# A change to a kernel

A Trainium2 kernel in Tile. Each change is traced through the code before it is run; then its result is given, and at the end why.

## The inputs

From the reference program:

~~~python
D_MODEL = 1024
BATCH = 1
SEQ = 1024
DEPTH = 1
HEAD_DIM = 64
N_ATTN_HEADS = 8
N_DELTA_HEADS = 8
ATTN_WIDTH = N_ATTN_HEADS * HEAD_DIM
DELTA_WIDTH = N_DELTA_HEADS * HEAD_DIM
MIX_WIDTH = ATTN_WIDTH + DELTA_WIDTH
DILATED_BRANCHES = ((128, 1), (512, 4), (2048, 16))
PAD_UNIT = 2048
N_BUCKETS = 32
MAX_DISTANCE = 2048
CONV_WIDTH = 4
CHUNK = 64
D_FF = (8 * D_MODEL + 3 * 256 - 1) // (3 * 256) * 256
IN_WIDTH = 3 * ATTN_WIDTH + 4 * DELTA_WIDTH + 2 * N_DELTA_HEADS
EPS = 1e-6
NEG_INF = -1e30
kernel_name = 'hybrid_dilated_attn_gated_deltanet_block'
_drawn_inputs = setup_inputs
def setup_inputs(seed: int = 0) -> dict:
    key = jax.random.key(seed)
    ks = jax.random.split(key, 20)
    f32 = jnp.float32
    def nrm(k, shape, scale):
        return jax.random.normal(k, shape, f32) * scale
    dt = jnp.exp(jax.random.uniform(ks[9], (DEPTH, N_DELTA_HEADS), f32,
                                    minval=math.log(1e-3), maxval=math.log(1e-1)))
    return {
        'x': nrm(ks[0], (BATCH, SEQ, D_MODEL), 1.0),
        'c': nrm(ks[1], (BATCH, D_MODEL), 1.0),
        'w_ada': nrm(ks[2], (DEPTH, D_MODEL, 6 * D_MODEL), 0.5 * D_MODEL ** -0.5),
        'b_ada': nrm(ks[3], (DEPTH, 6 * D_MODEL), 0.02),
        'norm_attn_g': 1.0 + nrm(ks[4], (DEPTH, D_MODEL), 0.05),
        'w_in': nrm(ks[5], (DEPTH, D_MODEL, IN_WIDTH), D_MODEL ** -0.5),
        'rel_bias': nrm(ks[6], (N_BUCKETS, N_ATTN_HEADS), 0.5),
        'conv_w': nrm(ks[7], (DEPTH, CONV_WIDTH, 3 * DELTA_WIDTH), CONV_WIDTH ** -0.5),
        'a_log': jnp.log(jax.random.uniform(ks[8], (DEPTH, N_DELTA_HEADS), f32, minval=1.0, maxval=16.0)),
        'dt_bias': dt + jnp.log(-jnp.expm1(-dt)),
        'delta_norm_g': 1.0 + nrm(ks[10], (DEPTH, HEAD_DIM), 0.05),
        'w_out': nrm(ks[11], (DEPTH, MIX_WIDTH, D_MODEL), MIX_WIDTH ** -0.5),
        'norm_ffn_g': 1.0 + nrm(ks[12], (DEPTH, D_MODEL), 0.05),
        'w_gate': nrm(ks[13], (DEPTH, D_MODEL, D_FF), D_MODEL ** -0.5),
        'w_up': nrm(ks[14], (DEPTH, D_MODEL, D_FF), D_MODEL ** -0.5),
        'w_down': nrm(ks[15], (DEPTH, D_FF, D_MODEL), D_FF ** -0.5),
        'final_norm_g': 1.0 + nrm(ks[16], (D_MODEL,), 0.05),
    }
def setup_inputs(seed=0):
    import zlib
    import numpy as np
    out = dict(_drawn_inputs(seed))
    spreads = {}
    factors = {'b_ada': 2.762,
     'norm_attn_g': 4.117,
     'rel_bias': 3.551,
     'delta_norm_g': 7.742,
     'norm_ffn_g': 4.118}
    for name, (base, spread) in spreads.items():
        noise = np.random.default_rng([zlib.crc32(name.encode()), seed]).standard_normal(out[name].shape)
        drawn = base * np.exp(spread * noise) if base else spread * noise
        out[name] = __import__('jax').numpy.asarray(drawn.astype(out[name].dtype))
    for name, factor in factors.items():
        out[name] = (out[name] * factor).astype(out[name].dtype)
    return out
~~~

## The kernel

This version passes the check below. Parts that the changes do not touch are left out, as marked.

~~~python
import math
from contextlib import ExitStack
import numpy as np
import concourse.bass as bass
import concourse.tile as tile
from concourse import mybir
from concourse.masks import make_identity
F32 = mybir.dt.float32
F32R = mybir.dt.float32r
AF = mybir.ActivationFunctionType
ALU = mybir.AluOpType
AX = mybir.AxisListType
PSUM = bass.MemoryType.PSUM
DRAM = bass.MemoryType.DRAM
P = 128
T = 1024
D = 1024
KT = D // P
TB = T // P
HALF = 512
FT = 22
SKEW = 4
TCB = 2
MODS = 2.0
EARLY = 1
EPS = 1e-6
BIG = 1e30
WSLOT = 544
def build(tc, I, out):
# ... lines 30 to 32 left out
    def pool(name, side="left", bufs=1, space=None):
        st = ExitStack()
        kw = {} if space is None else {"space": space}
        p = st.enter_context(
            tc.tile_pool(name=name, bufs=bufs, side=side, reuse_waits="tile", **kw)
        )
        return p, st
    cp = op(tc.tile_pool(name="cp", bufs=1))
    dr = op(tc.tile_pool(name="dr", bufs=1, space=DRAM))
    def const(shape, name, dt=F32):
        return cp.tile(shape, dt, name=name, tag=name)
    def urgent():
        return tc.high_priority(offset=6000)
# ... lines 46 to 60 left out
    def small(name, shape, src):
        t = const(shape, name)
        nc.sync.dma_start(t, src)
        return t
# ... lines 65 to 69 left out
    hh = [ph.tile([P, T], F32R, name=f"hh{k}", tag=f"hh{k}") for k in range(KT)]
    hl = [ph.tile([P, T], F32R, name=f"hl{k}", tag=f"hl{k}") for k in range(KT)]
    pg, spg = pool("pg", space=PSUM)
    def psb(name, tag, bufs):
        return pg.tile([P, HALF], F32, name=name, tag=tag, bufs=bufs)
    def gbank(name):
        return psb(name, "g", 2)
    def sbank(name):
        return psb(name, "s", 2)
    def tbank(name):
        return psb(name, "t", 2)
    def abank(name):
        return psb(name, "a", 1)
    def ybank(name):
        return psb(name, "y", 1)
    def start(name, tag, shape=None, dt=F32):
        n = {"xp": 2, "qk": 4, "lu": 5, "o": 2, "VN": 2, "R": 1, "tc": 2}.get(tag, 2)
        return pd.tile(shape or [P, T], dt, name=name, tag=tag, bufs=n)
    acc = start("acc", "kd")
    sqs = [start(f"sq{i}", "qd") for i in range(2)]
    ca = start("ca", "kt")
    nc.sync.dma_start(ca, I["c"].to_broadcast([P, D]))
# ... lines 92 to 98 left out
    def mod_load(i):
        was[i] = start(f"wa{i}", "qk")
        nc.sync.dma_start(was[i], I["wadaT"][i * P : (i + 1) * P])
    def mod_tile(i):
        if i not in was:
            mod_load(i)
        wa = was.pop(i)
        nc.vector.tensor_tensor_reduce(
            out=wa, in0=wa, in1=ca, scale=1.0, scalar=bada[:, i : i + 1],
            op0=ALU.mult, op1=ALU.add, accum_out=mod[:, i : i + 1],
        )
    def spread(ps, cols, name, tile_):
        n = cols.shape[1]
        parts = []
        for i in range(2):
            c = cp.tile([P, 4], F32R, name=f"sc{i}_{name}", tag=f"spc{i}", bufs=2)[:, 0:n]
# ... lines 115 to 126 left out
    def wsplit(src, n, name, eng=None, hurry=True):
        raw = wp.tile([P, slot], F32, name=f"wr_{name}", tag="wr", bufs=3)
        hi = wp.tile([P, slot], F32R, name=f"wh_{name}", tag="wh", bufs=5)
        lo = wp.tile([P, slot], F32R, name=f"wl_{name}", tag="wl", bufs=5)
        with urgent() if hurry else ExitStack():
            nc.sync.dma_start(raw[:, :n], src)
            nc.scalar.copy(hi[:, :n], raw[:, :n])
            (eng or nc.gpsimd).tensor_tensor(
                out=lo[:, :n], in0=raw[:, :n], in1=hi[:, :n].bitcast(F32), op=ALU.subtract
            )
        return hi, lo
    first = [b(f"f{j}") for j, b in enumerate([gbank] * 2 + [sbank] * 2 + [tbank] * 2 + [abank, ybank])]
    ws = {}
    def first_mm(bank, k):
        hf, j = bank // 4, bank % 4
        cs, w0 = slice(hf * HALF, (hf + 1) * HALF), slice(j * P, (j + 1) * P)
        for n_, (a, b) in enumerate(((ws[k][0], hh), (ws[k][1], hh), (ws[k][0], hl))):
            nc.tensor.matmul(
                first[bank], a[:, w0], b[k][:, cs], start=(k == 0 and n_ == 0), stop=(k == KT - 1 and n_ == 2)
            )
    wf = [start(f"wf{j}", ("dt", "xp")[j // 2], [P, 2, HALF]) for j in range(3)]
    wf = [wf[k // 2][:, k % 2] for k in range(5)]
    wf += [wp.tile([P, WSLOT], F32, name=f"wf{k}", tag="wr", bufs=3)[:, 0:HALF] for k in range(5, 8)]
    xts = [start(f"xt{k}", "lu" if k < 5 else ("vb" if k < 7 else "kd")) for k in range(KT)]
    def x_load(k):
        if k >= AHEAD:
            nc.vector.tensor_copy(xts[k][:, 0:1], G1[:, k - AHEAD : k - AHEAD + 1])
        nc.sync.dma_start(xts[k], I["xT"][k * P : (k + 1) * P])
    def w_load(k):
        nc.sync.dma_start(wf[k], I["wfirst"][k])
    AHEAD = 3
    def loads(k):
        mod_load(8 + k)
        x_load(k)
        w_load(k)
        if k > 0:
            mod_load(k - 1)
# ... lines 164 to 166 left out
    def shift(k):
        mod_tile(k)
        wr = wf[k]
        if k == 0:
            nc.vector.tensor_scalar(out=bacc, in0=wr, scalar1=mod[:, 0:1], scalar2=None, op0=ALU.mult)
        else:
            nc.vector.scalar_tensor_tensor(
                out=bacc, in0=wr, scalar=mod[:, k : k + 1], in1=bacc, op0=ALU.mult, op1=ALU.add
            )
    def square(k):
        sq = acc if k == 0 else sqs[k % 2]
        nc.scalar.activation(sq, xts[k], AF.Square)
        if k > 0:
            nc.gpsimd.tensor_tensor(out=acc, in0=acc, in1=sq, op=ALU.add)
    for k in range(KT):
        if k + 2 < KT:
# ... lines 183 to 186 left out
        hi = wp.tile([P, WSLOT], F32R, name=f"wh_f{k}", tag="wh", bufs=5)
        lo = wp.tile([P, WSLOT], F32R, name=f"wl_f{k}", tag="wl", bufs=5)
# ... lines 189 to 192 left out
        nc.vector.scalar_tensor_tensor(
            out=G1[:, k : k + 1], in0=mod[:, 8 + k : 9 + k], scalar=1.0, in1=ga[:, k : k + 1],
            op0=ALU.add, op1=ALU.mult,
        )
        for hf in range(2):
# ... lines 198 to 212 left out
    def first_end(bank):
        for k in range(KT - 3, KT):
            first_mm(bank, k)
        if bank < 2:
            for i in range(2):
                t = start(f"fr{bank}_{i}", ("o", "cs")[bank], [P, 256])
                nc.scalar.copy(t, first[bank][:, 256 * i : 256 * i + 256])
                raw.append(t)
# ... lines 221 to 231 left out
    for hf in range(2):
        if hf == 1:
            ps = gbank("rsb")
        for i in range(2):
            b = 4 * hf + 2 * i
            cs = slice(256 * i, 256 * i + 256)
            spread(ps[:, cs], r8[:, b : b + 2], f"n1_{b}", lambda n, j: start(n, ("VN", "R")[j], [P, 2, P], F32R))
            nc.scalar.copy(rs[:, b * P : b * P + 256], ps[:, cs])
    chain.__exit__(None, None, None)
# ... lines 241 to 247 left out
    R_d = dr.tile([8, 1152], F32, name="R_d")
    Rb_d = dr.tile([8, P, 1152], F32, name="Rb_d")
    for c0, c1 in ((0, 256), (256, 512), (512, 1024)):
        cs = slice(c0, c1)
        for k in range(KT):
            xt = xts[k]
            if k % 3 < 2:
# ... lines 255 to 258 left out
                nc.vector.scalar_tensor_tensor(
                    out=hl[k][:, cs], in0=xt[:, cs], scalar=mod[:, k : k + 1], in1=hh[k][:, cs].bitcast(F32),
                    op0=ALU.add, op1=ALU.subtract,
                )
            else:
# ... lines 264 to 272 left out
    for j in range(4):
# ... lines 274 to 283 left out
        nc.gpsimd.tensor_scalar(
            out=xp, in0=xp, scalar1=1.0, scalar2=fb[:, j : j + 1], op0=ALU.mult, op1=ALU.add
        )
        xps.append(xp)
# ... lines 288 to 293 left out
    class _:
        qk = dr.tile([8, P, T], F32, name="qk_d")
        va = dr.tile([TB, P, 512], F32, name="va_d")
        zg = dr.tile([2, TB, P, 256], F32, name="zg_d")
        G = dr.tile([64, P], F32, name="G_d")
        bp = dr.tile([2, 32, P], F32, name="bp_d")
        lt = dr.tile([2, P, 1024], F32, name="lt_d")
        tn = dr.tile([2, P, 1024], F32, name="tn_d")
        yd = dr.tile([6, P, T], F32, name="yd_d")
        cv = dr.tile([4, P, T], F32, name="cv_d")
        pj = dr.tile([6, P, T], F32, name="pj_d")
        R = Rb_d
        x2 = dr.tile([KT, P, T], F32, name="x2_d")
        xp = dr.tile([KT, P, T], F32, name="xp_d")
    def conv(ci, xp, dst):
        nc.scalar.activation(dst, xp, AF.Copy, scale=cw[:, ci, 3:4])
        for s_ in range(1, 4):
            nc.vector.scalar_tensor_tensor(
                out=dst[:, s_:T], in0=xp[:, 0 : T - s_], scalar=cw[:, ci, 3 - s_ : 4 - s_], in1=dst[:, s_:T],
                op0=ALU.mult, op1=ALU.add,
            )
        nc.scalar.activation(dst, dst, AF.Silu)
    kd, qd = {}, {}
    def gemm(ps, slabs, mh, ml, cs):
        n = len(slabs) * 4 * 3
        i = 0
        for (wh, wl), k0 in slabs:
            for k4 in range(4):
                w0 = slice(k4 * P, (k4 + 1) * P)
                for a, b in ((wh, mh), (wh, ml), (wl, mh)):
                    nc.tensor.matmul(ps, a[:, w0], b[k0 + k4][:, cs], start=(i == 0), stop=(i == n - 1))
                    i += 1
                yield 0.64
    def proj_d(col, name, evac):
        slabs = [(wsplit(I["wd"][col, s], 512, f"{name}_{s}"), 4 * s) for s in range(2)]
        for hf in range(2):
            ps = gbank(f"g_{name}_{hf}")
            yield from gemm(ps, slabs, hh, hl, slice(hf * HALF, (hf + 1) * HALF))
            evac(hf, ps)
    def proj_t(src, n, name, evac):
        slabs = [wsplit(src[s], 2 * n, f"{name}_{s}") for s in range(4)]
        for tb in range(TB):
            ps = gbank(f"g_{name}_{tb}")
            ts_ = slice(tb * P, (tb + 1) * P)
            i = 0
            for k in range(KT):
                wh, wl = slabs[k // 2]
                w0 = slice((k % 2) * n, (k % 2) * n + n)
                for a, b in ((hh, wh), (hl, wh), (hh, wl)):
                    nc.tensor.matmul(ps[:, :n], a[k][:, ts_], b[:, w0], start=(i == 0), stop=(i == 23))
                    i += 1
                yield 0.32
            evac(tb, ps)
    def run(gen):
        for _w in gen:
            pass
# ... lines 350 to 352 left out
    for j in range(5):
        n = min(256, 1152 - 256 * j)
        tbl = pd.tile([33, 256], F32, name=f"tbl{j}", tag="cs", bufs=2)
# ... lines 356 to 358 left out
        Rs = pd.tile([8, 256], F32, name=f"Rs{j}", tag="o", bufs=2)
# ... lines 360 to 364 left out
    def z_evac(g):
        n = 272 if g == 0 else 256
        def f(tb, ps):
            zt = pv.tile([P, 256], F32, name=f"zt{g}_{tb}", tag="zt", bufs=2)
            with urgent():
                nc.scalar.activation(zt, ps[:, 0:256], AF.Silu)
                if g == 0:
                    nc.scalar.copy(
                        ba[:, :, :, tb, :], ps[:, 256:272].rearrange("p (w g h) -> p w g h", w=2, g=2)
                    )
            nc.gpsimd.tensor_tensor(
                out=zt.rearrange("p (h d) -> p h d", h=4),
                in0=zt.rearrange("p (h d) -> p h d", h=4),
                in1=ngh.unsqueeze(1).to_broadcast([P, 4, 64]), op=ALU.mult,
            )
            nc.sync.dma_start(_.zg[g, tb], zt)
        return f
    run(proj_t(I["wz0"], 272, "z0", z_evac(0)))
    def c64(name):
        return const([P, 64], name)
# ... lines 385 to 388 left out
    def per_head(v):
        return v.rearrange("p (g h) -> p g h", g=2).unsqueeze(2).to_broadcast([P, 2, 8, 4])
    def v4(t):
        return t.rearrange("p (g n h) -> p g n h", g=2, n=8)
    nc.scalar.activation(t1, bl, AF.Tanh, scale=0.5)
    nc.vector.tensor_scalar(out=beta, in0=t1, scalar1=1.0, scalar2=0.5, op0=ALU.add, op1=ALU.mult)
    nc.scalar.activation(nalog, nalog, AF.Exp)
    for g in range(2):
        nc.vector.tensor_tensor(
            out=v4(t1)[:, g], in0=ba[:, 1, g], in1=dtb[:, 4 * g : 4 * g + 4].unsqueeze(1).to_broadcast([P, 8, 4]), op=ALU.add
        )
    nc.vector.scalar_tensor_tensor(out=t2, in0=t1, scalar=-1.0, in1=t1, op0=ALU.mult, op1=ALU.max)
    nc.scalar.activation(t2, t2, AF.Exp, scale=-1.0)
    nc.scalar.activation(t2, t2, AF.Ln, bias=ones[:, 0:1])
    nc.vector.scalar_tensor_tensor(out=t2, in0=t1, scalar=0.0, in1=t2, op0=ALU.max, op1=ALU.add)
    for g in range(2):
        nc.vector.tensor_tensor(
# ... lines 406 to 418 left out
    GT = pd.tile([64, P], F32, name="GT", tag="nbpT", bufs=1)
    nc.vector.tensor_copy(GT, ps[:64, 0:P])
    nc.sync.dma_start(_.G, GT)
    S = [[const([P, P], f"S{q}_{i}") for i in range(3)] for q in range(2)]
# ... lines 423 to 425 left out
    def bc(v, n):
        return v.unsqueeze(len(v.shape)).to_broadcast(list(v.shape) + [n])
    def delta_rows(g):
        dts = []
        for hl_ in range(4):
            dt_ = pd.tile([P, 8, P], F32, name=f"dt{g}_{hl_}", tag="lu", bufs=5)
# ... lines 432 to 444 left out
    def delta_norms(g):
        n = {}
        for name in ("rk", "eq", "nbp", "nbg", "kds", "lr"):
            n[name] = pd.tile([P, 8, 4], F32, name=f"{name}{g}", tag=name, bufs=2)
        return n
    def delta_turn(g, kind, q, src, norms=None, keep=False):
        hp = 2 * g + q
        if keep:
            ktt = pd.tile([P, 8, P], F32, name=f"kt{hp}", tag="kt", bufs=2)
        for hf in range(2):
# ... lines 455 to 460 left out
            if norms:
                sq = pd.tile([P, HALF], F32, name=f"sq{kind}{hp}_{hf}", tag="tm", bufs=1)
# ... lines 463 to 465 left out
            if norms:
                nc.vector.tensor_reduce(
                    out=norms["rk" if kind == "k" else "eq"][:, ns, 2 * q : 2 * q + 2],
                    in_=sq.rearrange("p (n e d) -> p n e d", n=4, e=2), axis=AX.X, op=ALU.add,
                )
        return ktt if keep else None
    def delta_prep(g, st, norms, kt, lts):
        rk, eq, nbp, nbg, kds, lr = (norms[k] for k in ("rk", "eq", "nbp", "nbg", "kds", "lr"))
        gs = slice(32 * g, 32 * g + 32)
        def g3(t):
            return t[:, gs].rearrange("p (n h) -> p n h", n=8)
# ... lines 477 to 484 left out
        nc.vector.tensor_scalar(
            out=eqf, in0=eqf, scalar1=EPS, scalar2=64 * EPS, op0=ALU.add, op1=ALU.mult
        )
        nc.vector.scalar_tensor_tensor(
# ... lines 489 to 494 left out
        nbpT = pd.tile([32, P], F32, name=f"nbpT{g}", tag="nbpT", bufs=1)
# ... lines 496 to 498 left out
        for hl_ in range(4):
# ... lines 500 to 503 left out
            qk = pd.tile([P, 8, P], F32, name=f"qk{g}_{hl_}", tag="qk", bufs=4)
            for dst, mov, wh in ((qk, qd[hp], "q"), (lt, kd[hp], "k")):
                for hf in range(2):
                    ps = sbank(f"kk{g}_{hl_}_{hf}_{wh}")
                    for j in range(4):
                        n = 4 * hf + j
                        nc.tensor.matmul(
                            ps[:, j * P : (j + 1) * P], kd[hp][rows, n * P : (n + 1) * P],
                            mov[rows, n * P : (n + 1) * P], start=True, stop=True,
                        )
# ... lines 514 to 527 left out
        for q in range(2):
# ... lines 529 to 534 left out
            eb = pd.tile([P, 8, P], F32, name=f"eb{hp}", tag="dt", bufs=2)
# ... lines 536 to 544 left out
            nc.gpsimd.tensor_tensor(
                out=qd[hp], in0=qd[hp], in1=eb.rearrange("p n i -> p (n i)"), op=ALU.mult
            )
        st.update(nbp=nbp, nbg=nbg, eq=eq, kt=kt, lts=lts, qks=qks, gs=gs)
    def delta_v(g, st, vps):
        st["vb"] = []
        for q in range(2):
            hp = 2 * g + q
            vd = pd.tile([P, T], F32, name=f"vd{hp}", tag="lu", bufs=5)
            conv(8 + hp, vps[q](), vd)
            vb = pd.tile([P, 8, P], F32, name=f"vb{hp}", tag="vb", bufs=2)
            bh = beta[:, st["gs"]].rearrange("p (n h) -> p n h", n=8)[:, :, 2 * q : 2 * q + 2]
            for hf in range(2):
                ps = sbank(f"trv{hp}_{hf}")
                for j in range(4):
                    nc.tensor.transpose(
                        ps[:, j * P : (j + 1) * P], vd[:, (4 * hf + j) * P : (4 * hf + j + 1) * P], ident
                    )
                nc.vector.tensor_tensor(
                    out=vb[:, 4 * hf : 4 * hf + 4].rearrange("p n (e d) -> p n e d", e=2),
                    in0=ps.rearrange("p (n e d) -> p n e d", n=4, e=2),
                    in1=bc(bh[:, 4 * hf : 4 * hf + 4], 64), op=ALU.mult,
                )
            st["vb"].append(vb)
    def delta_inverse(g, st):
        nt = pd.tile([P, 32, 32], F32, name=f"nt{g}", tag="dt", bufs=2)
        nc.sync.dma_start(nt.rearrange("p j i -> p (j i)"), _.lt[g])
        bpr = pd.tile([P, 32], F32, name=f"bpr{g}", tag="nbpT", bufs=1)
# ... lines 573 to 578 left out
        tt = pd.tile([P, 32, 32], F32, name=f"tt{g}", tag="dt", bufs=2)
# ... lines 580 to 582 left out
        for j in range(31):
            m = 31 - j
            tmp = pd.tile([P, 256], F32, name=f"tm{g}_{j}", tag="tm", bufs=1)
# ... lines 586 to 590 left out
            nc.vector.tensor_tensor(
                out=tt[:, j + 1 : 32, 0 : j + 1], in0=tt[:, j + 1 : 32, 0 : j + 1], in1=tv, op=ALU.add
            )
        nc.sync.dma_start(_.tn[g], ttf)
        tn = pd.tile([P, 32, 32], F32, name=f"tn{g}", tag="dt", bufs=2)
# ... lines 596 to 600 left out
        def head(hl_):
# ... lines 602 to 604 left out
            U = pd.tile([P, 8, P], F32, name=f"U{g}_{hl_}", tag="lu", bufs=5)
            st["U"].append(U)
            tc_ = pd.tile([P, 8, 64], F32, name=f"tc_{g}_{hl_}", tag="tc", bufs=TCB)
            t64, c2 = tc_[0:64], tc_[64:128]
            cs = pd.tile([P, 8, 32], F32, name=f"cs{g}_{hl_}", tag="cs", bufs=2)
# ... lines 610 to 619 left out
                bs = slice(32 * b, 32 * b + 32)
                nc.vector.transpose(U[bs, :, bs], tnh[bs])
            nc.scalar.copy(t64[0:32, :, 0:32], tnh[0:32])
            nc.scalar.copy(t64[32:64, :, 32:64], tnh[32:64])
            yield
            for b in (0, 2):
                up = slice(32 * b + 32, 32 * b + 64)
                nc.vector.tensor_tensor(out=cs[up], in0=pv[up, 0], in1=bc(nb[up], 32), op=ALU.mult)
            yield
            for n in range(8):
                nc.tensor.matmul(pv[32:64, 1, n, :], U[32:64, n, 32:64], cs[32:64, n, :], start=True, stop=True)
                for b in (0, 2):
                    lo = slice(32 * b, 32 * b + 32)
                    up = slice(32 * b + 32, 32 * b + 64)
                    nc.tensor.matmul(pv[lo, 1, n, :], cs[up, n, :], U[up, n, up], start=True, stop=True)
            yield
            nc.scalar.copy(t64[32:64, :, 0:32], pv[32:64, 1])
            nc.scalar.copy(U[0:32, :, 32:64], pv[0:32, 1])
            nc.scalar.copy(U[64:96, :, 96:128], pv[64:96, 1])
            yield
            ps = sbank(f"lw{g}_{hl_}")
            pw = ps.rearrange("p (n c) -> p n c", n=8)
            for n in range(8):
                nc.tensor.matmul(pw[64:128, n, :], lt[0:64, n, 64:128], t64[:, n, :], start=True, stop=True)
            yield
            nc.vector.tensor_tensor(out=c2, in0=pw[64:128], in1=bc(nb[64:128], 64), op=ALU.mult)
            yield
            ps = tbank(f"lx{g}_{hl_}")
            px_ = ps.rearrange("p (n c) -> p n c", n=8)
            for n in range(8):
                nc.tensor.matmul(px_[0:64, n, :], c2[:, n, :], U[64:128, n, 64:128], start=True, stop=True)
            yield
            nc.scalar.copy(U[0:64, :, 64:128], px_[0:64])
        heads = []
        for step in range(3 * SKEW + 8):
            if step % SKEW == 0 and step // SKEW < 4:
                heads.append(head(step // SKEW))
            for h in heads:
                next(h, None)
    def delta_scan(g, st):
        def state(n):
            r0 = 32 * g + 4 * n
            tk = slice(n * P, (n + 1) * P)
            So = [S[q][n % 3] for q in range(2)]
            Sn = [S[q][(n + 1) % 3] for q in range(2)]
            VN = pd.tile([P, 4, 64], F32, name=f"VN{g}_{n}", tag="VN", bufs=2)
            R = pd.tile([P, 4, 64], F32, name=f"R{g}_{n}", tag="R", bufs=1) if n > 0 else None
            bank = [tbank(f"st{g}_{n}_{q}") for q in range(2)]
            for q in range(2):
                if n > 0:
                    nc.tensor.matmul(bank[q][:, 0:P], kd[2 * g + q][:, tk], So[q], start=True, stop=True)
            for q in range(2):
                for e in range(2):
                    h = 2 * q + e
                    if n > 0:
                        nc.vector.scalar_tensor_tensor(
                            out=R[:, h, :], in0=bank[q][:, 64 * e : 64 * e + 64], scalar=st["nbg"][:, n, h : h + 1],
                            in1=st["vb"][q][:, n, 64 * e : 64 * e + 64], op0=ALU.mult, op1=ALU.add,
                        )
            for q in range(2):
                for e in range(2):
                    h = 2 * q + e
                    rhs = R[:, h, :] if n > 0 else st["vb"][q][:, n, 64 * e : 64 * e + 64]
                    nc.tensor.matmul(
                        bank[q][:, P + 64 * e : P + 64 * e + 64], st["U"][h][:, n, :], rhs, start=True, stop=True
                    )
            for q in range(2):
                nc.scalar.copy(VN[:, 2 * q : 2 * q + 2, :].rearrange("p h d -> p (h d)"), bank[q][:, P : 2 * P])
            if n < 7:
                for q in range(2):
                    nc.tensor.matmul(
                        bank[q][:, 2 * P : 3 * P], st["kt"][q][:, n, :],
                        VN[:, 2 * q : 2 * q + 2, :].rearrange("p h d -> p (h d)"), start=True, stop=True,
                    )
                for q in range(2):
                    for e in range(2):
                        bl_ = slice(64 * e, 64 * e + 64)
                        pv = bank[q][bl_, 2 * P + 64 * e : 2 * P + 64 * e + 64]
                        if n == 0:
                            nc.vector.tensor_copy(Sn[q][bl_, bl_], pv)
                        else:
                            nc.vector.scalar_tensor_tensor(
                                out=Sn[q][bl_, bl_], in0=So[q][bl_, bl_],
                                scalar=eGl[bl_, r0 + 2 * q + e : r0 + 2 * q + e + 1], in1=pv, op0=ALU.mult, op1=ALU.add,
                            )
            kept[n] = VN, So
        def readout(n, VN, So):
            tk = slice(n * P, (n + 1) * P)
            ps = (ybank if g == 0 else sbank)(f"o{g}_{n}")
            for q in range(2):
                if n > 0:
                    nc.tensor.matmul(
                        ps[:, q * P : (q + 1) * P], qd[2 * g + q][:, tk], So[q], start=True, stop=False,
                        skip_group_check=True,
                    )
                for e in range(2):
                    h = 2 * q + e
                    nc.tensor.matmul(
                        ps[:, 64 * h : 64 * h + 64], st["qks"][h][:, n, :], VN[:, h, :], start=(n == 0),
                        stop=True, skip_group_check=True,
                    )
            o = pd.tile([P, 4, 64], F32, name=f"o{g}_{n}", tag="o", bufs=2)
            nc.scalar.copy(o.rearrange("p h d -> p (h d)"), ps[:, 0:256])
            zt = pd.tile([P, 256], F32, name=f"zl{g}_{n}", tag="zl", bufs=1)
            nc.sync.dma_start(zt, _.zg[g, n])
            sq = pd.tile([P, 4, 64], F32, name=f"os{g}_{n}", tag="os", bufs=1)
            nc.gpsimd.tensor_tensor(out=sq, in0=o, in1=o, op=ALU.mult)
            f = pd.tile([P, 4], F32, name=f"of{g}_{n}", tag="of", bufs=2)
            nc.vector.tensor_reduce(out=f, in_=sq, axis=AX.X, op=ALU.add)
            nc.vector.scalar_tensor_tensor(
                out=f, in0=f, scalar=1.0 / 64, in1=st["eq"][:, n, :], op0=ALU.mult, op1=ALU.add
            )
            nc.gpsimd.tensor_tensor(out=f, in0=f, in1=mhalf[:, 0:4], op=ALU.pow)
            nc.vector.tensor_tensor(out=o, in0=o, in1=bc(f, 64), op=ALU.mult)
            nc.vector.tensor_tensor(
                out=o.rearrange("p h d -> p (h d)"), in0=o.rearrange("p h d -> p (h d)"), in1=zt, op=ALU.mult
            )
            return o
        def turn(n, o):
            tk = slice(n * P, (n + 1) * P)
            ps = (abank if g == 0 else sbank)(f"yt{g}_{n}")
            for q in range(2):
                nc.tensor.transpose(
                    ps[:, q * P : (q + 1) * P], o[:, 2 * q : 2 * q + 2, :].rearrange("p h d -> p (h d)"), ident
                )
            yt = pd.tile([P, 2, P], F32, name=f"yt{g}_{n}", tag="yt", bufs=1)
            nc.scalar.copy(yt.rearrange("p q t -> p (q t)"), ps[:, 0:256])
            nc.sync.dma_start(_.yd[2 * g : 2 * g + 2, :, tk].rearrange("q p t -> p q t"), yt)
        kept, outs = {}, {}
        for n in range(8 + 3):
            if n < 8:
                state(n)
            if 1 <= n <= 8:
                outs[n - 1] = readout(n - 1, *kept.pop(n - 1))
            if n >= 3:
                turn(n - 3, outs.pop(n - 3))
    QA, KA, QD, KD, VD = 0, 4, 8, 12, 16
    def va_evac(c):
        def f(tb, ps):
            t = pv.tile([P, 256], F32, name=f"va{c}_{tb}", tag="vt", bufs=2)
            with urgent():
                nc.scalar.copy(t, ps[:, 0:256])
            nc.sync.dma_start(_.va[tb, :, 256 * c : 256 * c + 256], t)
        return f
    def to_xp(xp):
        def f(hf, ps):
            with urgent():
                nc.scalar.copy(xp[:, hf * HALF : (hf + 1) * HALF], ps)
        return f
    def spill(name, dst):
        def f(hf, ps):
            for i in range(2):
                t = pv.tile([P, 256], F32, name=f"sp_{name}_{hf}_{i}", tag="vt", bufs=2)
                with urgent():
                    nc.scalar.copy(t, ps[:, 256 * i : 256 * i + 256])
                nc.sync.dma_start(dst[:, HALF * hf + 256 * i : HALF * hf + 256 * i + 256], t)
        return f
    mq = const([P, 32, 4], "mq")
    def modulation():
        for q in range(4):
            cs = slice(256 * q, 256 * q + 256)
            ca = pv.tile([P, 256], F32, name=f"ca{q}", tag="mc", bufs=1)
            nc.sync.dma_start(ca, I["c"][:, cs].to_broadcast([P, 256]))
            nc.scalar.activation(ca, ca, AF.Silu)
            for i in range(16, 48):
                wa = pv.tile([P, 256], F32, name=f"wb{i}_{q}", tag="zt", bufs=2)
                nc.sync.dma_start(wa, I["wadaT"][i * P : (i + 1) * P, cs])
                nc.vector.tensor_tensor_reduce(
                    out=wa, in0=wa, in1=ca, scale=1.0, scalar=bada[:, i : i + 1] if q == 0 else mq[:, i - 16, q - 1 : q],
                    op0=ALU.mult, op1=ALU.add, accum_out=mq[:, i - 16, q : q + 1],
                )
                yield
        nc.vector.tensor_copy(mod[:, 16:48], mq[:, :, 3])
        nc.vector.scalar_tensor_tensor(
            out=G2, in0=mod[:, 32:40], scalar=1.0, in1=gff, op0=ALU.add, op1=ALU.mult
        )
    done = set()
    mods = modulation()
    def others():
        xps = []
        for q in range(2):
            xp = pd.tile([P, T], F32, name=f"xp_v{q}", tag="xp", bufs=2)
            yield from proj_d(VD + q, f"vd{q}", to_xp(xp))
            vxp[q] = xp
        def group1(which):
            for i, (kind, col) in enumerate((("kd", KD), ("qd", QD), ("vd", VD))):
                if kind in which:
                    for q in range(2):
                        yield from proj_d(col + 2 + q, f"{kind}{2 + q}", spill(f"{kind}{q}", _.pj[2 * i + q]))
                    done.add(kind)
        yield from group1(("kd", "qd"))
        yield from proj_t(I["wz1"], 256, "z1", z_evac(1))
        for c in range(2):
            yield from proj_t(I["wva"][c], 256, f"va{c}", va_evac(c))
        yield from group1(("vd",))
        for hp in range(4):
            for col, kk in ((KA, 4), (QA, 0)):
                yield from proj_d(col + hp, f"a{kk}_{hp}", spill(f"a{kk}_{hp}", _.qk[kk + hp]))
            done.add(hp)
    def mixed():
        t = 0.0
        for c in others():
            yield c
            t += c
            if t > MODS and "vd" in done:
                t -= MODS
                next(mods, None)
        run(mods)
    vxp = {}
    fill = mixed()
    def until(ready):
        while not ready():
            next(fill)
    def fetch(i, name):
        xp = pd.tile([P, T], F32, name=f"xp_{name}", tag="xp", bufs=2)
        nc.sync.dma_start(xp, _.pj[i])
        return xp
    def delta_early():
        for j in range(4):
            kind, q = ("k", j) if j < 2 else ("q", j - 2)
            t = pd.tile([P, T], F32, name=f"cv{j}", tag="dt", bufs=2)
            conv((4 if kind == "k" else 0) + 2 + q, fetch(j, f"{kind}{2 + q}"), t)
            delta_turn(1, kind, q, t, norms=norms[1])
            nc.sync.dma_start(_.cv[j], t)
    norms = [delta_norms(g) for g in range(2)]
    def delta(g):
        st = {}
        kt = []
        for j in range(4):
            kind, q = ("k", j) if j < 2 else ("q", j - 2)
            hp = 2 * g + q
            t = pd.tile([P, T], F32, name=f"{kind}d{hp}", tag=f"{kind}d", bufs=2)
            (kd if kind == "k" else qd)[hp] = t
            if g == 0:
                conv((4 if kind == "k" else 0) + hp, xps[j], t)
                kt.append(delta_turn(g, kind, q, t, norms=norms[0], keep=kind == "k"))
            else:
                nc.sync.dma_start(t, _.cv[j])
                if kind == "k":
                    kt.append(delta_turn(g, kind, q, t, keep=True))
        delta_prep(g, st, norms[g], kt[0:2], delta_rows(g))
        if g == 0:
            until(lambda: 1 in vxp)
        else:
            until(lambda: "vd" in done)
        delta_v(g, st, [lambda q=q: vxp[q] if g == 0 else fetch(4 + q, f"v{2 + q}") for q in range(2)])
        delta_inverse(g, st)
        if g == 0:
            until(lambda: "qd" in done)
        delta_scan(g, st)
        if g == 0:
            delta_early()
    delta(0)
    delta(1)
    until(lambda: EARLY - 1 in done)
    run(mods)
    sd.close()
    pa, sa = pool("pa")
    turns = [0]
    def scores(name):
        turns[0] += 1
        return abank(name) if turns[0] % 3 == 0 else sbank(name)
    yh, yl = {}, {}
    def att_load(hp):
        va = pa.tile([P, TB, P], F32, name=f"va{hp}", tag="va", bufs=2)
        nc.sync.dma_start(va, _.va[:, :, P * hp : P * hp + P].rearrange("b p d -> p b d"))
        hs = []
        for e in range(2):
            h = 2 * hp + e
            raws = []
            for kk in (0, 4):
                r = pa.tile([P, T], F32, name=f"raw{kk}_{h}", tag="raw", bufs=2)
                for i in range(2):
                    nc.sync.dma_start(r[64 * i : 64 * i + 64], _.qk[kk + hp, 64 * e : 64 * e + 64, :])
                raws.append(r)
            QS = pa.tile([P, T], F32R, name=f"QS{h}", tag="QS", bufs=3)
            KS = pa.tile([P, T], F32R, name=f"KS{h}", tag="KS", bufs=3)
            if e == 0:
                KL = pa.tile([P, T], F32R, name=f"KL{hp}", tag="KL", bufs=2)
            top, low = slice(64 * e, 64 * e + 64), slice(64 - 64 * e, 128 - 64 * e)
            nc.scalar.mul(QS, raws[0], -0.125)
            nc.vector.scalar_tensor_tensor(
                out=QS[low], in0=raws[0][low], scalar=-0.125, in1=QS[low].bitcast(F32),
                op0=ALU.mult, op1=ALU.subtract,
            )
            nc.scalar.copy(KS, raws[1])
            nc.gpsimd.tensor_tensor(out=KL[top], in0=raws[1][top], in1=KS[top].bitcast(F32), op=ALU.subtract)
            ng = pa.tile([P, T], F32, name=f"ng{h}", tag="ng", bufs=2)
            nc.sync.dma_start(
                ng,
                bass.AP(tensor=_.R.tensor, offset=_.R[h, 0:1, :].offset + 127, ap=[[1151, P], [1, T]]),
            )
            hs.append((QS, KS, KL, ng))
        return va, hs
    loaded = {}
    ybanks = {}
    def att_score(hp, qb, e):
        h = 2 * hp + e
        nk = (qb + 1) * P
        qs = slice(qb * P, qb * P + P)
        QS, KS, KL, ng = loaded[hp][1][e]
        X = pa.tile([P, T], F32, name=f"X{h}_{qb}", tag="X", bufs=3)
        sc = pa.tile([P, 4], F32, name=f"sc{h}_{qb}", tag="sc", bufs=6)
        m = None
        for c0 in range(0, nk, HALF):
            c1 = min(nk, c0 + HALF)
            ps = scores(f"S{h}_{qb}_{c0}")
            nc.tensor.matmul(ps[:, 0 : c1 - c0], QS[:, qs], KS[:, c0:c1], start=True, stop=False)
            nc.tensor.matmul(
                ps[:, 0 : c1 - c0], QS[64 * e : 64 * e + 64, qs], KL[64 * e : 64 * e + 64, c0:c1],
                start=False, stop=True,
            )
            i = c0 // HALF
            u = P * (7 - qb)
            nc.vector.tensor_tensor_reduce(
                out=X[:, c0:c1], in0=ps[:, 0 : c1 - c0], in1=ng[:, u + c0 : u + c1], scale=1.0,
                scalar=(3e38 if m is None else m), op0=ALU.add, op1=ALU.min, accum_out=sc[:, i : i + 1],
            )
            m = sc[:, i : i + 1]
        nc.scalar.activation(X[:, 0:nk], X[:, 0:nk], AF.Exp, scale=-1.0, bias=m, accum_out=sc[:, 2:3])
        nc.vector.reciprocal(sc[:, 3:4], sc[:, 2:3])
        nc.gpsimd.tensor_scalar(
            out=X[:, 0:nk], in0=X[:, 0:nk], scalar1=sc[:, 3:4], scalar2=0.0, op0=ALU.mult, op1=ALU.add
        )
        return X
    def att_turn(hp, qb, e, X):
        h = 2 * hp + e
        et = pa.tile([P, TB, P], F32, name=f"et{h}_{qb}", tag="et", bufs=4)
        for c0 in range(0, qb + 1, 4):
            c1 = min(qb + 1, c0 + 4)
            ps = tbank(f"tr{h}_{qb}_{c0}")
            for kb in range(c0, c1):
                nc.tensor.transpose(ps[:, (kb - c0) * P : (kb - c0 + 1) * P], X[:, kb * P : kb * P + P], ident)
            eo = et[:, c0:c1].rearrange("p b q -> p (b q)")
            if c0 > 0:
                nc.vector.tensor_copy(eo, ps[:, 0 : (c1 - c0) * P])
            else:
                nc.scalar.copy(eo, ps[:, 0 : (c1 - c0) * P])
        return et
    def att_value(hp, qb, ets):
        va = loaded[hp][0]
        if qb % 4 == 0:
            ybanks[hp] = ybank(f"y{hp}_{qb}")
        yps = ybanks[hp]
        yc = slice((qb % 4) * P, (qb % 4 + 1) * P)
        for kb in range(qb + 1):
            for e in range(2):
                nc.tensor.matmul(
                    yps[64 * e : 64 * e + 64, yc], va[:, kb, 64 * e : 64 * e + 64], ets[e][:, kb, :],
                    start=(kb == 0), stop=(kb == qb),
                )
        if qb % 4 == 3:
            cs = slice((qb - 3) * P, (qb + 1) * P)
            if hp < EARLY:
                t = pa.tile([P, HALF], F32, name=f"yo{hp}_{qb}", tag="xo", bufs=3)
                nc.scalar.copy(t, yps)
                nc.sync.dma_start(_.yd[4 + hp, :, cs], t)
                return
            nc.scalar.copy(yh[hp][:, cs], yps)
            nc.vector.tensor_tensor(out=yl[hp][:, cs], in0=yps, in1=yh[hp][:, cs].bitcast(F32), op=ALU.subtract)
    def attend(hps):
        units = [(hp, qb) for hp in hps for qb in range(TB)]
        xs, ets = {}, {}
        for i in range(len(units) + 2):
            if i < len(units):
                hp, qb = units[i]
                if hp not in loaded:
                    loaded[hp] = att_load(hp)
                if qb == 2 and hp < 3 and hp + 1 in done:
                    loaded[hp + 1] = att_load(hp + 1)
                xs[i] = []
                for e in range(2):
                    xs[i].append(att_score(hp, qb, e))
            if 1 <= i <= len(units):
                hp, qb = units[i - 1]
                ets[i - 1] = []
                for e in range(2):
                    ets[i - 1].append(att_turn(hp, qb, e, xs[i - 1][e]))
                del xs[i - 1]
            if i >= 2:
                hp, qb = units[i - 2]
                att_value(hp, qb, ets.pop(i - 2))
    def out_delta():
        for d in range(KT):
            slabs = [(wsplit(I["wo"][d, 1], 512, f"wo{d}_1"), 4)]
            for hf in range(2):
                cs = slice(hf * HALF, (hf + 1) * HALF)
                xo = pa.tile([P, HALF], F32, name=f"xo{d}_{hf}", tag="xo", bufs=3)
                nc.sync.dma_start(xo, I["xT"][d * P : (d + 1) * P, cs])
                ps = gbank(f"wo{d}_1_{hf}")
                yield from gemm(ps, slabs, yh, yl, cs)
                with urgent():
                    nc.vector.scalar_tensor_tensor(
                        out=xo, in0=ps, scalar=mod[:, 16 + d : 17 + d], in1=xo, op0=ALU.mult, op1=ALU.add,
                    )
                nc.sync.dma_start(_.xp[d, :, cs], xo)
    attend(range(EARLY))
    run(fill)
    sh_.close()
    py, sy = pool("py", side="right")
    for k in range(KT):
        yh[k] = py.tile([P, T], F32R, name=f"yh{k}", tag=f"yh{k}")
        yl[k] = py.tile([P, T], F32R, name=f"yl{k}", tag=f"yl{k}")
    def y_load(k, i):
        for hf in range(2):
            cs = slice(hf * HALF, (hf + 1) * HALF)
            r = pa.tile([P, HALF], F32, name=f"ydr{k}_{hf}", tag="xo", bufs=3)
            nc.sync.dma_start(r, _.yd[i, :, cs])
            nc.scalar.copy(yh[k][:, cs], r)
            nc.vector.tensor_tensor(out=yl[k][:, cs], in0=r, in1=yh[k][:, cs].bitcast(F32), op=ALU.subtract)
    for k in range(4, 8):
        y_load(k, k - 4)
    attend(range(EARLY, 4))
    for k in range(EARLY):
        y_load(k, 4 + k)
    run(out_delta())
    sa.close()
    pf, sf = pool("pf")
    px, sx = pool("px")
    h2h = [pf.tile([P, T], F32R, name=f"h2h{k}", tag=f"h2h{k}") for k in range(KT)]
    h2l = [pf.tile([P, T], F32R, name=f"h2l{k}", tag=f"h2l{k}") for k in range(KT)]
    for hf in range(2):
        cs = slice(hf * HALF, (hf + 1) * HALF)
        acc = pf.tile([P, HALF], F32, name=f"acc2_{hf}", tag="acc2", bufs=1)
        x2 = []
        for d in range(KT):
            slabs = [(wsplit(I["wo"][d, 0], 512, f"wo{d}_0_{hf}"), 0)]
            t = px.tile([P, HALF], F32, name=f"x2_{d}_{hf}", tag="x2", bufs=12)
            nc.sync.dma_start(t, _.xp[d, :, cs])
            ps = gbank(f"wo{d}_0_{hf}")
            run(gemm(ps, slabs, yh, yl, cs))
            with urgent():
                nc.vector.scalar_tensor_tensor(
                    out=t, in0=ps, scalar=mod[:, 16 + d : 17 + d], in1=t, op0=ALU.mult, op1=ALU.add,
                )
            x2.append(t)
            if d == 0:
                nc.scalar.activation(acc, t, AF.Square)
            else:
                sq = pf.tile([P, HALF], F32, name=f"sq2_{hf}_{d}", tag="sq2", bufs=2)
                nc.scalar.activation(sq, t, AF.Square)
                nc.gpsimd.tensor_tensor(out=acc, in0=acc, in1=sq, op=ALU.add)
            nc.sync.dma_start(_.x2[d, :, cs], t)
        ps = tbank(f"ssq2_{hf}")
        nc.tensor.matmul(ps, ones, acc, start=True, stop=True)
        rs = pf.tile([P, HALF], F32, name=f"rs2_{hf}", tag="rs2", bufs=1)
        nc.scalar.activation(rs, ps, AF.Sqrt, bias=eps1, scale=1.0 / D)
        nc.vector.reciprocal(rs, rs)
        for d in range(KT):
# ... lines 1069 to 1073 left out
            nc.vector.scalar_tensor_tensor(
                out=h2l[d][:, cs], in0=t, scalar=mod[:, 24 + d : 25 + d], in1=h2h[d][:, cs].bitcast(F32),
                op0=ALU.add, op1=ALU.subtract,
            )
    sx.close()
# ... lines 1079 to 1082 left out
    act = [pc.tile([P, T], F32, name=f"act{f}", tag=f"act{f}") for f in range(FT)]
    def fbank(name):
        return pq.tile([P, HALF], F32, name=name, tag="f", bufs=8)
# ... lines 1086 to 1102 left out
    def down(hf, s):
        cs = slice(hf * HALF, (hf + 1) * HALF)
        dps = [fbank(f"dp{hf}_{4 * s + j}") for j in range(4)]
        for f in range(FT):
            ah = pz.tile([P, HALF], F32R, name=f"ah{hf}_{s}_{f}", tag="ah", bufs=4)
            al_ = pz.tile([P, HALF], F32R, name=f"al{hf}_{s}_{f}", tag="al", bufs=4)
# ... lines 1109 to 1112 left out
            for j in range(4):
                w0 = slice(j * P, (j + 1) * P)
                for n_, (a, b) in enumerate(((wh, ah), (wh, al_), (wl, ah))):
                    nc.tensor.matmul(
                        dps[j], a[:, w0], b, start=(f == 0 and n_ == 0), stop=(f == FT - 1 and n_ == 2)
                    )
        xr = []
        for j in range(4):
            d = 4 * s + j
            t = pz.tile([P, HALF], F32, name=f"xr{hf}_{d}", tag="xr", bufs=12)
            nc.sync.dma_start(t, _.x2[d, :, cs])
            with urgent():
                nc.vector.scalar_tensor_tensor(
                    out=t, in0=dps[j], scalar=mod[:, 40 + d : 41 + d], in1=t, op0=ALU.mult, op1=ALU.add
                )
            sq = pz.tile([P, HALF], F32, name=f"sq3_{hf}_{d}", tag="sq3", bufs=3)
# ... lines 1129 to 1131 left out
            else:
                a = pz.tile([P, HALF], F32, name=f"acc3_{hf}_{d}", tag="acc3", bufs=3)
                nc.gpsimd.tensor_tensor(out=a, in0=accs[hf], in1=sq, op=ALU.add)
                accs[hf] = a
            xr.append(t)
        return xr
    def final(hf, xr):
# ... lines 1139 to 1142 left out
        r4 = pz.tile([P, 4], F32, name=f"r4_{hf}", tag="r4", bufs=2)
        nc.scalar.activation(r4, ps[:, 0:4], AF.Sqrt, bias=eps1, scale=1.0 / D)
        nc.vector.reciprocal(r4, r4)
        dg = pz.tile([P, 4, P], F32, name=f"dg3_{hf}", tag="dg3", bufs=1)
# ... lines 1147 to 1169 left out
def _bucket_table():
    d = 1023 - np.arange(1152)
    dist_f = np.maximum(d, 1).astype(np.float32)
    large = 16 + (np.log(dist_f / np.float32(16)) / np.float32(math.log(128)) * np.float32(16)).astype(np.int32)
    bucket = np.where(d < 16, d, np.minimum(large, 31))
    count = sum(((d >= 0) & (d % r == 0) & (d <= w)).astype(int) for w, r in ((128, 1), (512, 4), (2048, 16)))
    t = np.zeros((33, 1152), np.float32)
    ok = count > 0
    t[bucket[ok], np.nonzero(ok)[0]] = 1.0
    t[32] = np.where(ok, np.log(np.maximum(count, 1)), -BIG).astype(np.float32)
    return t
def _layout(x, c, w_ada, b_ada, norm_attn_g, w_in, rel_bias, conv_w, a_log, dt_bias,
            delta_norm_g, w_out, norm_ffn_g, w_gate, w_up, w_down, final_norm_g):
    A = {k: np.asarray(v) for k, v in locals().items() if k not in ("A",)}
    ct = np.ascontiguousarray
    def halves(w):
        n = w.shape[1] // P
        return ct(w.reshape(2, 4, P, n, P).transpose(3, 0, 2, 1, 4).reshape(n, 2, P, 512))
    def quarters(w):
        n = w.shape[1]
        return ct(w.reshape(4, 2, P, n).transpose(0, 2, 1, 3).reshape(4, P, 2 * n))
    def cols(v):
        return ct(v.reshape(-1, P).T)
    w = A["w_in"][0]
    qa, ka, va, qd, kd, vd, z, b, a = np.split(w, np.cumsum([512] * 7 + [8]), axis=1)
    first = np.concatenate([kd[:, :256], qd[:, :256]], axis=1)
    return {
        "xT": ct(A["x"][0].T),
# ... lines 1198 to 1207 left out
        "wfirst": ct(first.reshape(KT, P, 512)),
        "wd": halves(np.concatenate([qa, ka, qd, kd, vd], axis=1)),
        "wz0": quarters(np.concatenate([z[:, :256], b, a], axis=1)),
        "wz1": quarters(z[:, 256:]),
        "wva": np.stack([quarters(va[:, :256]), quarters(va[:, 256:])]),
        "rel": ct(A["rel_bias"]),
        "tbl": _bucket_table(),
# ... lines 1215 to 1219 left out
def kernel(**inputs):
    import concourse.bacc as _bacc
    from concourse.bass_utils import run_bass_kernel_spmd as _run
    nc = _bacc.Bacc("TRN2", target_bir_lowering=False, num_devices=1)
    arrays, aps = {}, {}
    for name, a in _layout(**inputs).items():
        arrays[f"in_{name}"] = a
        aps[name] = nc.dram_tensor(f"in_{name}", a.shape, mybir.dt.from_np(a.dtype), kind="ExternalInput").ap()
    out = nc.dram_tensor("out_xT", (D, T), F32, kind="ExternalOutput").ap()
# ... lines 1229 to 1233 left out
~~~

## The check

Each version is built for the chip and then run in the instruction-level simulator with its race detector on. The run must end, and the outputs must be finite and agree with the reference within bounds. A version can fail by a data race, a semaphore race, a deadlock, NaN or inf, wrong values, a read of memory that it has not written, or a refusal by the build. The simulator fills memory that was never written with NaN and refuses most reads of bytes that still belong to an earlier tile. Tile gives a tile its slot at its first write; tiles of one tag take their slots in the order in which the code first writes them, while other ready work may be reordered; a deadlock over slots is found when the kernel is built. The race detector takes semaphore waits and drains, with what follows from them, as order. Queue order serves between TensorE's matmuls and transposes, except in the row-tile case below; on another engine it does not order a compute instruction's write after an earlier compute instruction's read, whatever the distance. It also counts as data races, when nothing orders them, two engines on one PSUM bank and 32-partition quadrant, reads included; two matmuls from different row tiles of one tiling mode into one bank and quadrant; and two Pool instructions in which different Q7 cores both read or both write the same 16 partitions, the cores being counted from each operand's start partition. A wait on an engine's compute instruction covers its earlier compute instructions. Most reads of SBUF or PSUM bytes last written under another tensor's name are refused, padding included.

## Change 1, to the kernel above

~~~diff
--- before.py
+++ after.py
@@ -807,11 +807,12 @@
                     for q in range(2):
                         yield from proj_d(col + 2 + q, f"{kind}{2 + q}", spill(f"{kind}{q}", _.pj[2 * i + q]))
                     done.add(kind)
-        yield from group1(("kd", "qd"))
+        yield from group1(("kd", "qd", "vd"))
         yield from proj_t(I["wz1"], 256, "z1", z_evac(1))
+        done.add("z1")
         for c in range(2):
             yield from proj_t(I["wva"][c], 256, f"va{c}", va_evac(c))
-        yield from group1(("vd",))
+        done.add("va")
         for hp in range(4):
             for col, kk in ((KA, 4), (QA, 0)):
                 yield from proj_d(col + hp, f"a{kk}_{hp}", spill(f"a{kk}_{hp}", _.qk[kk + hp]))
@@ -821,7 +822,7 @@
         for c in others():
             yield c
             t += c
-            if t > MODS and "vd" in done:
+            if t > MODS and "va" in done:
                 t -= MODS
                 next(mods, None)
         run(mods)
@@ -864,8 +865,7 @@
             until(lambda: "vd" in done)
         delta_v(g, st, [lambda q=q: vxp[q] if g == 0 else fetch(4 + q, f"v{2 + q}") for q in range(2)])
         delta_inverse(g, st)
-        if g == 0:
-            until(lambda: "qd" in done)
+        until(lambda: ("qd", "z1")[g] in done)
         delta_scan(g, st)
         if g == 0:
             delta_early()
~~~

### Trace

1. The diff, hunk by hunk.
 - `group1(("kd", "qd", "vd"))`: the `vd` projections move ahead of z1 and va. They touch `g` banks, tags `wr`/`wh`/`wl`/`vt`, and DRAM `_.pj[4]`, `_.pj[5]`.
 - `done.add("z1")` and `done.add("va")`: new Python flags. The old trailing `group1(("vd",))` goes.
 - `mixed`: the modulation gate becomes `"va" in done`. It touches tags `zt`, `mc`, and `mq`, `mod`.
 - `delta`: `until(lambda: ("qd", "z1")[g] in done)` now stands before both scans. No shape, tag or bank count changes.

2. Who writes `_.pj`? For i=0,1,2 `_.pj[2 * i + q]` gives 0,1 for kd, 2,3 for qd, 4,5 for vd. With one tuple `enumerate` still visits all three entries, so i=2 for vd. `done.add(kind)` runs only once both q have been exhausted, their last `evac(1, ps)` included. delta(1) calls `until(lambda: "vd" in done)` before `fetch(4 + q, ...)`, so both rows are traced as written before the load. For delta_early, `fetch(j)` with j=0..3 needs kd and qd. delta(0) waits for "qd", added after "kd". Both are covered.

3. Who writes `_.zg[1, n]` before the g=1 readout? Previously "vd" came after z1 and implied it; now it does not. At the return of `until("vd")` the generator is suspended after the first yield of `proj_t(wz1)`, so only three matmuls into `g_z1_0` exist and no zg row does. Does anything printed before the scan read zg[1]? `delta_v` reads `vxp`/pj, `cw`, `beta` and `ident`; the printed part of `delta_inverse` reads `_.lt[g]` and writes `_.tn`. Its left-out lines are not guessed at. Then `("qd", "z1")[1]` is "z1". That flag is set after tb=0..7 have each called `evac`, which writes `_.zg[g, tb]`. Readouts n=0, 4 and 7 find rows 0, 4 and 7 written. The new `until` closes this. For g=0, zg[0] came from the fully run `run(proj_t(I["wz0"]...))`.

4. Who writes `_.va` before `att_load(0)`? `until(lambda: EARLY - 1 in done)` waits for 0, which is added after both va passes and the hp=0 QA/KA columns. All 512 columns of `_.va`, and `_.qk[4]`, `_.qk[0]`, are written. Later hp are gated by `hp + 1 in done` or by `run(fill)`. Closed.

5. Does the suspended generator make a slot cycle? At `until("qd")` it is now inside `vd2`: two slabs held (2 of 5 `wh`, 2 of 5 `wl`) and one of two `g` banks. Before it held z1's four slabs. At `until("vd")` it holds z1's four slabs and one `g` bank. At `until("z1")` it holds va0's four slabs and one `g` bank. The printed delta code takes PSUM from `s`, `t`, `y`, `a` and SBUF from pd, none of it `g`, `wr`, `wh`, `wl`. The transition vd3 to z1 needs four new `wh` with two old ones whose matmuls are all traced already, so each slot's release precedes its next first write in code order. The `wr` tiles that `wsplit` makes, with 3 bufs, are read only inside `wsplit`, before the next one. Closed.

6. Tags `vt` and `zt`. `spill` allocates, copies and stores each `vt` tile in one callback, as `va_evac` does, so vd then va rotates cleanly through 2 slots. `zt` is shared by z1 and `modulation`. Could the two interleave? The gate "va" is set after z1 is complete, as "vd" was. Each `next(mods)` also finishes its `wb` tile before yielding. Had the gate stayed on "vd", they would interleave, still without a held tile.

7. Modulation amount. Sum at the gate: vd0/vd1 20.5, group1 61.4, z1 20.5, va 41, about 143 in either order. Afterwards each 0.64 yield steps mods once. hp=0 gives about 32 steps of 128, and `run(mods)` finishes the rest before attention. `mod[:, 16:48]` is therefore written before `out_delta` and the FFN read it. The later `next(mods, None)` on an exhausted generator is harmless.

8. Pool lifetime. `sd.close()` follows `until(0 in done)`. Only the `xp_v` tiles of `others` use pd, and they precede group1. The postponed va and hp=0 work uses pg, wp and pv, and is traced before the close. Closed.

9. PSUM sharing. The suspended `g` bank stays in one accumulation group, with no other matmul traced into that bank. The Trainium skill's PSUM page limits the `first_mm` clear to its own bank and quadrants, so delta matmuls in other banks leave that partial sum alone. Operands and accumulation order within each projection are unchanged.

10. Weighing. No fault was found. The riskiest access is the g=1 load `nc.sync.dma_start(zt, _.zg[g, n])`, closed by `until(lambda: ("qd", "z1")[g] in done)`. The forecast is a pass, with slight doubt from the left-out lines of the delta helpers.

Verdict before the run: it passes the check (chance of passing: 94 in 100).

### Result

The version passed the check.

## Why change 1 passed

A near version produced NaN or inf:

~~~text
NonfiniteError: zg_d_682 has 32768 nan elements, 100%
~~~

From that version to this one:

~~~diff
--- before.py
+++ after.py
@@ -810,4 +810,5 @@
         yield from group1(("kd", "qd", "vd"))
         yield from proj_t(I["wz1"], 256, "z1", z_evac(1))
+        done.add("z1")
         for c in range(2):
             yield from proj_t(I["wva"][c], 256, f"va{c}", va_evac(c))
@@ -865,6 +866,5 @@
         delta_v(g, st, [lambda q=q: vxp[q] if g == 0 else fetch(4 + q, f"v{2 + q}") for q in range(2)])
         delta_inverse(g, st)
-        if g == 0:
-            until(lambda: "qd" in done)
+        until(lambda: ("qd", "z1")[g] in done)
         delta_scan(g, st)
         if g == 0:
~~~

The easiest thing to break was the load `nc.sync.dma_start(zt, _.zg[g, n])` for g = 1. Its rows are written only in `z_evac(1)`, which `proj_t(I["wz1"], 256, ...)` drives. In the old order, `"vd" in done` implied that z1 had finished. With `group1(("kd", "qd", "vd"))` first, that wait returns with only the first three z1 matmuls traced and no `_.zg[1, tb]` stored.

`until(lambda: ("qd", "z1")[g] in done)` restores the order. The flag `done.add("z1")` comes after all eight `evac(tb, ps)` calls, so every store is traced before the first readout of `delta_scan(1)`, and Tile can make the loads depend on the stores.

The near version has the moved projections but neither that flag nor a wait on z1 for g = 1; its `until` before `delta_scan` stands under `if g == 0`, and for g = 1 only the wait on "vd" is left. Its message reports 32768 NaN elements in `zg_d`, 100%. That is 128 × 256, exactly one `[P, 256]` block, read while never written; likely `_.zg[1, 0]`, since readout 0 comes first. The deciding rules are the code's trace order and the check's NaN fill of unwritten memory.

The trace in hindsight. The forecast was right. Step 3 decided it: it found the lost implication between "vd" and z1, followed the suspended generator, and closed the doubt with the new `until`. Recounted: step 7's total is 20.48 + 61.44 + 20.48 + 40.96 = 143.36, and hp=0 gives 2 × 16 = 32 steps of 128. In step 5, `vd2` holds two slabs, while z1 and va0 hold four each. Step 3 left the hidden lines of `delta_inverse` open, and step 10 did the same for the delta helpers. The pass settles both, and step 5's slot question, for the build and the simulator only; no chip run is shown.

To carry over. When work in a generator is reordered, list every consumer whose wait names a later stage and relied on an earlier one having finished, here z1 behind "vd". Give each such DRAM buffer its own flag, set after its last store is traced and awaited before its first load.
